# Rework of the output tail: post-norm gain applied on VectorE straight from PSUM, squares moved to the gate buffer, one fused final step per row tile

A Trainium2 kernel in raw Bass, reviewed for correctness before it was run.

## The reference

~~~python
import jax, jax.numpy as jnp
from jax import lax
import numpy as np
D_MODEL = 1024
BATCH = 1
SEQ = 2048
DEPTH = 1
D_CONV = D_MODEL
CONV_WIDTH = 3
HEAD_DIM = 64
N_HEADS = D_MODEL // HEAD_DIM
N_KV_HEADS = 2
GROUP = N_HEADS // N_KV_HEADS
D_ATTN = N_HEADS * HEAD_DIM
D_KV = N_KV_HEADS * HEAD_DIM
WINDOW = 128
BLOCK = WINDOW
ROPE_THETA = 10000.0
RMS_EPS = 1e-6
SPLITS = (D_CONV, D_CONV, D_CONV, D_CONV, D_ATTN, D_KV, D_KV, D_ATTN, D_MODEL, D_MODEL)
D_IN = int(sum(SPLITS))
SPLIT_IDX = [int(s) for s in np.cumsum(SPLITS)[:-1]]
kernel_name = "hybrid_shortconv_swa_sink_gated_merge"
def rmsnorm(x, g):
    xf = x.astype(jnp.float32)
    y = xf * lax.rsqrt(jnp.mean(xf * xf, axis=-1, keepdims=True) + RMS_EPS)
    return (y * g.astype(jnp.float32)).astype(x.dtype)
def short_gated_conv(xc, bg, cg, w_conv):
    u = cg * xc
    t = u.shape[1]
    u_pad = jnp.pad(u, ((0, 0), (CONV_WIDTH - 1, 0), (0, 0)))
    y = w_conv[0] * u_pad[:, 0:t]
    for tap in range(1, CONV_WIDTH):
        y = y + w_conv[tap] * u_pad[:, tap:tap + t]
    return bg * y
def rope(z, positions):
    inv_freq = ROPE_THETA ** (-jnp.arange(0, HEAD_DIM, 2, dtype=jnp.float32) / HEAD_DIM)
    ang = positions.astype(jnp.float32)[:, None] * inv_freq[None, :]
    cos = jnp.cos(ang)[:, None, :]
    sin = jnp.sin(ang)[:, None, :]
    zf = z.astype(jnp.float32)
    z1, z2 = zf[..., :HEAD_DIM // 2], zf[..., HEAD_DIM // 2:]
    out = jnp.concatenate([z1 * cos - z2 * sin, z2 * cos + z1 * sin], axis=-1)
    return out.astype(z.dtype)
def sliding_window_attention(q, k, v, sinks):
    b, t = q.shape[0], q.shape[1]
    nblk = t // BLOCK
    qb = q.reshape(b, nblk, BLOCK, N_KV_HEADS, GROUP, HEAD_DIM).transpose(1, 0, 2, 3, 4, 5)
    def band(z):
        zb = z.reshape(b, nblk, BLOCK, N_KV_HEADS, HEAD_DIM)
        prev = jnp.concatenate([jnp.zeros_like(zb[:, :1]), zb[:, :-1]], axis=1)
        return jnp.concatenate([prev, zb], axis=2).transpose(1, 0, 2, 3, 4)
    kb, vb = band(k), band(v)
    qi = jnp.arange(BLOCK)[:, None]
    kj = jnp.arange(2 * BLOCK)[None, :]
    in_band = (kj > qi) & (kj <= qi + BLOCK)
    sink = sinks.astype(jnp.float32).reshape(N_KV_HEADS, GROUP, 1, 1)
    scale = HEAD_DIM ** -0.5
    def one_block(args):
        blk, qblk, kblk, vblk = args
        logits = jnp.einsum('bqkgd,bskd->bkgqs', qblk, kblk).astype(jnp.float32) * scale
        valid = in_band & (kj >= BLOCK - blk * BLOCK)
        logits = jnp.where(valid, logits, -jnp.inf)
        m = jnp.maximum(jnp.max(logits, axis=-1, keepdims=True), sink)
        p = jnp.exp(logits - m)
        denom = jnp.sum(p, axis=-1, keepdims=True) + jnp.exp(sink - m)
        probs = (p / denom).astype(vblk.dtype)
        return jnp.einsum('bkgqs,bskd->bqkgd', probs, vblk)
    out = lax.map(one_block, (jnp.arange(nblk), qb, kb, vb))
    return out.transpose(1, 0, 2, 3, 4, 5).reshape(b, t, D_ATTN)
def hybrid_layer(x, g_pre, g_post, w_in, w_conv, sinks, w_proj_conv, w_proj_attn, w_out):
    b, t, _ = x.shape
    h = rmsnorm(x, g_pre)
    proj = jnp.einsum('btd,de->bte', h, w_in)
    xc, bg, cg, zc, q, k, v, za, ga, gb = jnp.split(proj, SPLIT_IDX, axis=-1)
    ua = jax.nn.silu(zc) * short_gated_conv(xc, bg, cg, w_conv)
    ya = jnp.einsum('btc,cd->btd', ua, w_proj_conv)
    positions = jnp.arange(t)
    q = rope(q.reshape(b, t, N_HEADS, HEAD_DIM), positions)
    k = rope(k.reshape(b, t, N_KV_HEADS, HEAD_DIM), positions)
    v = v.reshape(b, t, N_KV_HEADS, HEAD_DIM)
    ub = jax.nn.silu(za) * sliding_window_attention(q, k, v, sinks)
    yb = jnp.einsum('bta,ad->btd', ub, w_proj_attn)
    merged = jax.nn.sigmoid(ga) * ya + jax.nn.sigmoid(gb) * yb
    y = jnp.einsum('btd,de->bte', merged, w_out)
    return x + rmsnorm(y, g_post)
def setup_inputs(seed: int = 0) -> dict:
    key = jax.random.key(seed)
    ks = jax.random.split(key, 10)
    f32 = jnp.float32
    x = jax.random.normal(ks[0], (BATCH, SEQ, D_MODEL), f32)
    g_pre = 1.0 + 0.05 * jax.random.normal(ks[1], (DEPTH, D_MODEL), f32)
    g_post = 1.0 + 0.05 * jax.random.normal(ks[2], (DEPTH, D_MODEL), f32)
    w_in = jax.random.normal(ks[3], (DEPTH, D_MODEL, D_IN), f32) * D_MODEL ** -0.5
    w_conv = jax.random.normal(ks[4], (DEPTH, CONV_WIDTH, D_CONV), f32) * CONV_WIDTH ** -0.5
    sinks = 0.5 * jax.random.normal(ks[5], (DEPTH, N_HEADS), f32)
    w_proj_conv = jax.random.normal(ks[6], (DEPTH, D_CONV, D_MODEL), f32) * D_CONV ** -0.5
    w_proj_attn = jax.random.normal(ks[7], (DEPTH, D_ATTN, D_MODEL), f32) * D_ATTN ** -0.5
    w_out = jax.random.normal(ks[8], (DEPTH, D_MODEL, D_MODEL), f32) * D_MODEL ** -0.5
    return {"x": x, "g_pre": g_pre, "g_post": g_post, "w_in": w_in, "w_conv": w_conv,
            "sinks": sinks, "w_proj_conv": w_proj_conv, "w_proj_attn": w_proj_attn, "w_out": w_out}
def reference(x, g_pre, g_post, w_in, w_conv, sinks, w_proj_conv, w_proj_attn, w_out):
    for layer in range(DEPTH):
        x = hybrid_layer(x, g_pre[layer], g_post[layer], w_in[layer], w_conv[layer], sinks[layer],
                         w_proj_conv[layer], w_proj_attn[layer], w_out[layer])
    return x
_drawn_inputs = setup_inputs
def setup_inputs(seed=0):
    import zlib
    import numpy as np
    out = dict(_drawn_inputs(seed))
    spreads = {}
    factors = {'sinks': 8.0}
    for name, (base, spread) in spreads.items():
        noise = np.random.default_rng([zlib.crc32(name.encode()), seed]).standard_normal(out[name].shape)
        drawn = base * np.exp(spread * noise) if base else spread * noise
        out[name] = __import__('jax').numpy.asarray(drawn.astype(out[name].dtype))
    for name, factor in factors.items():
        out[name] = (out[name] * factor).astype(out[name].dtype)
    return out
~~~

## The kernel before

This version passed the check below.

Parts that the change does not touch are left out, as marked.

~~~python
from contextlib import ExitStack
import numpy as np
import concourse.bass as bass
from concourse import mybir
F32 = mybir.dt.float32
F32R = mybir.dt.float32r
ACT = mybir.ActivationFunctionType
ALU = mybir.AluOpType
P = 128
SEQ, D = 2048, 1024
KT = D // P
T = 512
NQ = SEQ // T
TT = T // P
HEADS, HD, KVH = 16, 64, 2
UNIT_HEADS = 4
GROUPS = HEADS // UNIT_HEADS
UNITS = TT * GROUPS
EPS = 1e-6
MASKED = -1e30
KV, Q, ZA, GATES, CONV, YA, YB, Y, PAIRS = 0, 1, 5, 9, 17, 33, 37, 41, 45
JOBS = 2 * PAIRS
SLABS = 4
LEAD = 2
ROPED = 1 + HEADS // 2
def build(nc, x, wjobs, g_pre, g_post, w_conv, sinks, tables, masks, out):
    ctx = ExitStack()
    with ctx:
        def sbuf(name, shape, dtype=F32):
            return ctx.enter_context(nc.sbuf_tensor(name, shape, dtype))
        def psum(name, shape):
            return ctx.enter_context(nc.psum_tensor(name, shape, F32))
        def sem(name):
            return ctx.enter_context(nc.semaphore(name))
# ... lines 35 to 70 left out
            return ap.bitcast(F32)
        prob = [work[:, i * 2 * T:(i + 1) * 2 * T].rearrange("p (h k) -> p h k", h=UNIT_HEADS)
                for i in range(2)]
        c_in, c_y, c_gate = (work[:, i * T:(i + 1) * T] for i in range(3))
        c_u = work[:, 3 * T:4 * T + 2]
        xs = gpost = work[:, 0:D]
        v_raw = gb[:, 0, :]
        rot = [gb[:, 1 + i, :] for i in range(2)]
        qr = [gb[:, (3, 6)[i], :] for i in range(2)]
        silu_tmp = [gb[:, 4 + i, :] for i in range(2)]
        def token_rows(tensor):
            return tensor.rearrange("p (t a) n -> p t (a n)", t=TT)
        x_first, x_last, y_out = token_rows(za[:, :, :]), token_rows(ga), token_rows(gb)
        y_right, y_squares = za[:, 0:TT, :], za[:, TT:2 * TT, :]
        y_scaled_row = work[:, D:2 * D]
        pt_hi = [m_hi[:, 2 * i:2 * i + 2, :] for i in range(2)]
        pt_lo = [m_lo[:, 2 * i:2 * i + 2, :] for i in range(2)]
        gemm_ps = psum("gemm_ps", [P, 2, T])
        gemm = [gemm_ps[:, k, :] for k in range(2)]
        left_ps = psum("left_ps", [P, TT, T])
        s_flat, t_flat = (left_ps[:, 2 * i:2 * i + 2, :].rearrange("p k t -> p (k t)") for i in range(2))
        s_ps = s_flat.rearrange("p (h k) -> p h k", h=UNIT_HEADS)
        t_ps = t_flat.rearrange("p (c n) -> p c n", n=P)
        ov_ps = psum("ov_ps", [P, 2, T])
        o_flat = ov_ps[:, 0, :]
        o_ps = o_flat.rearrange("p (h t) -> p h t", h=UNIT_HEADS)
        v_ps = ov_ps[:, 1, :].rearrange("p (b g d) -> p b g d", b=TT, g=KVH)
# ... lines 98 to 146 left out
        halo_in = sem("halo_in")
        tap_done = sem("tap_done")
        z_sig = sem("z_sig")
        ua_mixed = sem("ua_mixed")
        ua_hi_ready = sem("ua_hi_ready")
        ua_ready = sem("ua_ready")
        merge_sig = sem("merge_sig")
        merged = sem("merged")
        m_hi_ready = sem("m_hi_ready")
        m_ready = sem("m_ready")
        tail_loaded = sem("tail_loaded")
        y_mean = sem("y_mean")
        y_moved = sem("y_moved")
        y_msq = sem("y_msq")
        y_rstd = sem("y_rstd")
        y_scaled = sem("y_scaled")
        y_summed = sem("y_summed")
        y_added = sem("y_added")
        out_stored = sem("out_stored")
        N_CONSTS = 4 * 16
        def done(q, pair, k):
            return q * 2 * JOBS + pair * 4 + 2 * k + 2
        def freed(q, pair):
            return q * (Y + 1) + pair + 1
        def loaded(q, pair):
            return q * PAIRS + pair + 1
        def unit(q, u):
            return q * UNITS + u + 1
        def steps(i):
            last = isinstance(i, int)
# ... lines 177 to 181 left out
        def _(sp):
            for t in range(TT):
                sp.dma_start(x_first[:, t, :], x[t * P:(t + 1) * P, :]).then_inc(x_first_loaded[t], 16)
                if t == 0:
                    sp.dma_start(gpre[:, :], g_pre.broadcast_to([P, D])).then_inc(gain_loaded, 16)
                    sp.dma_start(ident[:, :], masks[:, 0:P]).then_inc(gain_loaded, 16)
            for k in range(2):
                sp.dma_start(w_raw[:, k, :], wjobs[k]).then_inc(w_loaded[k], 16)
            sp.dma_start(band[:, :, :], masks[:, P:3 * P].rearrange("p (a k) -> p a k", a=2)).then_inc(consts_loaded, 16)
            sp.dma_start(mask[:, :, :], masks[:, 3 * P:5 * P].rearrange("p (a k) -> p a k", a=2)).then_inc(consts_loaded, 16)
            sp.dma_start(taps[:, :, :], w_conv).then_inc(consts_loaded, 16)
            sp.dma_start(sink[:, :], sinks.broadcast_to([P, HEADS])).then_inc(consts_loaded, 16)
            def load_pair(q, pair, nxt):
                for k in range(2):
                    sp.wait_ge(w_lo_ready, done(q, pair, k))
                    sp.dma_start(w_raw[:, k, :], wjobs[2 * nxt + k]).then_inc(w_loaded[k], 16)
            def loads(q, first, end):
                with sp.Fori(first, end) as pair:
                    load_pair(q, pair, pair + 1)
            def load_rope(q):
                sp.dma_start(rope[:, :, :], tables[q].rearrange("p (a t) -> p a t", a=2)).then_inc(rope_loaded, 16)
            def quarter(q, last):
                loads(q, 0, YA)
                if not last:
                    sp.wait_ge(roped, (q + 1) * ROPED)
                    load_rope(q + 1)
                if last:
                    loads(q, YA, Y + 1)
                else:
                    with sp.Fori(0, TT) as t:
                        load_pair(q, YA + 2 * t, YA + 2 * t + 1)
                        sp.wait_ge(ua_ready, KT * (q + 1))
                        sp.wait_ge(h_transposed, TT * (q + 1) + t)
                        sp.dma_start(xs, x[bass.ds((q + 1) * T + t * P, P), :]).then_inc(xs_loaded, 16)
                        load_pair(q, YA + 2 * t + 1, YA + 2 * t + 2)
                    load_pair(q, Y, Y + 1)
                sp.wait_ge(m_ready, KT * (q + 1))
                if not last:
                    sp.wait_ge(h_transposed, TT * (q + 2))
                sp.dma_start(x_last, x[bass.ds(q * T, T), :].rearrange("(t p) d -> p t d", p=P)).then_inc(tail_loaded, 16)
                sp.dma_start(gpost, g_post.broadcast_to([P, D])).then_inc(tail_loaded, 16)
                loads(q, Y + 1, PAIRS - 1)
                if not last:
                    load_pair(q, PAIRS - 1, 0)
            load_rope(0)
            with sp.Fori(0, NQ - 1) as q:
                quarter(q, False)
            quarter(NQ - 1, True)
        @block.tensor
        def _(pe):
            def job(q, pair, k, hi, lo, tiles=None, per_quarter=KT, first=False):
                if tiles is not None:
                    pe.wait_ge(tiles, per_quarter * (q + 1) - 1)
                if not first:
                    pe.wait_ge(bank_free[k], freed(q, pair) - 1)
                for kt in range(KT):
                    if kt % (KT // 2) == 0:
                        pe.wait_ge(w_lo_ready, done(q, pair, k) - 1 + kt // (KT // 2))
                    if kt == KT - 1 and tiles is not None:
                        pe.wait_ge(tiles, per_quarter * (q + 1))
                    for n, (w, moving) in enumerate(((w_lo[k], hi), (w_hi[k], lo), (w_hi[k], hi))):
                        ins = nc.tensor.matmul(gemm[k][:, :], w[:, kt, :], moving[:, kt, :],
                                               start=kt == 0 and n == 0, stop=kt == KT - 1 and n == 2)
                    if kt % (KT // 2) == KT // 2 - 1:
                        ins.then_inc(half_job, 1)
            def jobs(q, first, end, *operand):
                with pe.Fori(first, end) as pair:
# ... lines 249 to 251 left out
            ub = (qu[:, 0:HEADS:2, :], qu[:, 1:HEADS:2, :])
            def transpose_h(ready, src, dst, read=0):
                pe.wait_ge(x_normed, ready)
                if read:
                    pe.wait_ge(h_ready, read)
                for c in range(KT):
                    ins = nc.tensor.transpose(dst[:, c, :], src[:, c * P:(c + 1) * P], ident[:, :])
                ins.then_inc(h_transposed, 1)
            def scores(q, u):
                b, g = divmod(u, GROUPS)
                if u == 0:
                    pe.wait_ge(rope_lo, (q + 1) * ROPED)
                if u > 0:
                    pe.wait_ge(scores_used, unit(q, u) - 1)
# ... lines 266 to 270 left out
            def transpose_p(q, u):
                pe.wait_ge(probs_ready, unit(q, u))
                for part in range(2):
                    for head in range(UNIT_HEADS):
                        ins = nc.tensor.transpose(t_ps[:, UNIT_HEADS * part + head, :],
                                                  prob[u % 2][:, head, part * P:(part + 1) * P], ident[:, :])
                ins.then_inc(pt_ready, 1)
            def values(q, u):
                b, g = divmod(u, GROUPS)
                pe.wait_ge(pt_lo_ready, unit(q, u))
                if u > 0:
                    pe.wait_ge(o_added, unit(q, u) - 1)
                if u == 0:
                    pe.wait_ge(v_ready, q + 1)
                for n in range(4):
                    part, pt = n // 2, (pt_lo, pt_hi)[n % 2][u % 2]
                    ins = nc.tensor.matmul(o_flat, vv[:, b + part, g // 2, :],
                                           pt[:, part, :], start=n == 0, stop=n == 3)
                ins.then_inc(o_ready, 1)
            def output_job(q, j, last):
                half, slab = divmod(j, SLABS)
                pair, k = Y + j // 2, j % 2
                w = [w_part[k][:, :, :].rearrange("p (a c) n -> p a (c n)", a=2) for w_part in (w_hi, w_lo)]
                pe.wait_ge(w_lo_ready, done(q, pair, k) - 1)
                if half == 0:
                    pe.wait_ge(m_ready, q * KT + 2 * slab + 2)
                if j == SLABS:
                    for parity in range(2):
                        pe.wait_ge(bank_free[parity], freed(q, Y - 1))
                for t in range(TT):
                    bank = right_ps[t] if half else left_ps[:, t, :]
                    if j == 0 and t == 2 and not last:
                        pe.wait_ge(h_ready, TT * (q + 2))
                    for a in range(2):
                        if t == 0 and a == 1:
                            pe.wait_ge(w_lo_ready, done(q, pair, k))
                        for n, (m_part, w_part) in enumerate(((m_lo, w[0]), (m_hi, w[1]), (m_hi, w[0]))):
                            ins = nc.tensor.matmul(bank, m_part[:, 2 * slab + a, t * P:(t + 1) * P], w_part[:, a, :],
                                                   start=slab == 0 and a == 0 and n == 0,
                                                   stop=slab == SLABS - 1 and a == 1 and n == 2)
                    if t % 2 == 1:
                        ins.then_inc(half_job, 1)
            def head(q, before):
                pe.wait_ge(h_ready, TT * (q + 1))
                for k in range(2):
                    job(q, KV, k, *h, first=before is None)
                jobs(q, Q, ZA, *h)
                if before is not None:
                    pe.wait_ge(y_moved, 2 * (before + 1))
                pe.wait_ge(bank_free[1], freed(q, KV))
                for b in range(TT):
                    ins = nc.tensor.transpose(v_ps[:, b, :, :].rearrange("p g d -> p (g d)"),
                                              v_raw[:, b * P:(b + 1) * P], ident[:, :])
                ins.then_inc(v_transposed, 1)
                for k in range(2):
                    job(q, ZA, k, *h)
            def quarter(q, last):
                jobs(q, ZA + 1, GATES - 1, *h)
                job(q, GATES - 1, 0, *h)
                scores(q, 0)
                job(q, GATES - 1, 1, *h)
# ... lines 332 to 352 left out
                if not last:
                    head(q + 1, q)
            pe.wait_ge(gain_loaded, 2 * 16)
            for t in range(TT):
                transpose_h(t + 1, x_first[:, t, :], row_tiles[t])
# ... lines 358 to 362 left out
        def _(act):
            def copy(dst, src):
                return nc.scalar.activation(dst, src, ACT.Copy)
            def rotate(q, pair, k):
                act.wait_ge(half_job, done(q, pair, k))
                for a in range(4):
                    b = a ^ 1
                    ins = copy(rot[k][32 * b:32 * b + 32, :], gemm[k][32 * a:32 * a + 32, :])
                ins.then_inc(rot_ready, 1)
            def q_hi(q, n, k, head):
                act.wait_ge(roped, q * ROPED + n + 1)
                copy(qu[0:HD, head, :], qr[k][0:HD, :])
                copy(qu[HD:P, head + 1, :], qr[k][HD:P, :]).then_inc(rope_hi, 1)
            def exps(q, u, k):
                act.wait_ge(negmax_ready, unit(q, u))
# ... lines 378 to 381 left out
            def split_p(q, u, k):
                act.wait_ge(pt_ready, unit(q, u))
                copy(pt_hi[k], t_flat.rearrange("p (a n) -> p a n", a=2)).then_inc(pt_hi_ready, 1)
            def move_o(q, u):
                act.wait_ge(o_ready, unit(q, u))
                copy(otmp[0:HD, :, :], o_ps[HD:P, 0:UNIT_HEADS:2, :])
                copy(otmp[HD:P, :, :], o_ps[0:HD, 1:UNIT_HEADS:2, :]).then_inc(o_moved, 1)
            def ub_hi(q, u, b, g):
                act.wait_ge(ub_gated, unit(q, u))
# ... lines 391 to 393 left out
                nc.scalar.activation(gates[:, row, :], gates[:, row, :], ACT.Sigmoid).then_inc(merge_sig, 1)
            def yb_hi(q, tile):
                act.wait_ge(merged, q * KT + tile + 1)
                act.wait_ge(half_job, done(q, YB, 0))
                copy(m_hi[:, tile, :], gb[:, tile, :]).then_inc(m_hi_ready, 1)
            def input_squares(n):
                act.wait_ge(xs_loaded, 16 * (n - TT + 1))
                act.wait_ge(h_ready, n)
                nc.scalar.activation(t_flat, xs, ACT.Square, scale=D ** -0.5, accum_out=mean[:, 0:1]).then_inc(x_mean, 1)
            def input_hi(n, t, src):
                act.wait_ge(h_transposed, n + 1)
                copy(h_hi[:, :, bass.ds(t * P, P)], src).then_inc(h_hi_ready, 1)
            def squares_y(src, t, column):
                nc.scalar.activation(y_squares[:, t, :], src, ACT.Square, scale=D ** -0.5,
                                     accum_out=mean[:, column:column + 1]).then_inc(y_mean, 1)
            def store_rows(n, row):
                act.dma_start(out[bass.ds(n * P, P), :], row).then_inc(out_stored, 16)
            def attention_gate(q, pair, k):
                act.wait_ge(half_job, done(q, pair, k))
                nc.scalar.activation(silu_tmp[k], gemm[k][:, :], ACT.Sigmoid).then_inc(gate_sig, 1)
            def store_y(n, row):
                act.wait_ge(y_summed, n + 1)
                store_rows(n, row)
            def head(q, before):
                rotate(q, KV, 0)
                act.wait_ge(half_job, done(q, KV, 1))
                copy(v_raw, gemm[1][:, :]).then_inc(bank_free[1], 1)
                act.wait_ge(kv_carried, q + 1)
                act.wait_ge(roped, q * ROPED + 1)
                for g in range(KVH):
                    for half in range(2):
                        ins = copy(kk[HD * half:HD * (half + 1), g, 0, P:P + T], qr[0][HD * g:HD * (g + 1), :])
                ins.then_inc(rope_hi, 1)
                rotate(q, Q, 0)
                rotate(q, Q, 1)
# ... lines 429 to 436 left out
                act.wait_ge(v_transposed, q + 1)
                copy(vv[:, 1:1 + TT, :, 0:HD], v_ps[:, :, :, :]).then_inc(v_hi_ready, 1)
                attention_gate(q, ZA, 0)
                q_hi(q, 2 * TT, 1, HEADS - 2)
# ... lines 441 to 443 left out
            def conv_c(q, c):
                act.wait_ge(half_job, done(q, CONV + 2 * c, 0))
                copy(c_in, gemm[0][:, :]).then_inc(bank_free[0], 1)
            def conv_gate(q, c):
                act.wait_ge(half_job, done(q, CONV + 2 * c + 1, 1))
                nc.scalar.activation(c_gate, gemm[1][:, :], ACT.Sigmoid).then_inc(z_sig, 1)
                act.wait_ge(ua_mixed, q * KT + c + 1)
                copy(m_hi[:, c, :], c_y).then_inc(ua_hi_ready, 1)
            def quarter(q, last):
# ... lines 453 to 482 left out
                with act.Fori(1, KT) as c:
                    act.wait_ge(bank_free[1], freed(q, CONV + 2 * c - 1))
                    conv_c(q, c)
                    conv_gate(q, c)
                for first, row, evac in ((YA, 0, False), (YB, KT, True)):
# ... lines 488 to 492 left out
                    else:
                        with act.Fori(0, TT // 2) as i:
                            n = TT * (q + 1) + (first - YA) // 2 + i
                            for k in range(4):
                                merge_sigmoid(row + 4 * i + k)
                                if evac:
                                    yb_hi(q, 4 * i + k)
                                if k == 0:
                                    input_squares(n)
                                if k == 2:
                                    input_hi(n, (first - YA) // 2 + i, t_ps[:, :, :])
                act.wait_ge(half_job, done(q, Y + 1, 1))
                for t in range(TT):
                    squares_y(left_ps[:, t, :], t, TT + t)
                act.wait_ge(y_mean, q * 2 * TT + TT)
                for t in range(TT):
                    if t % 2 == 0:
                        act.wait_ge(half_job, done(q, PAIRS - 1, 1) - 1 + t // 2)
                    squares_y(right_ps[t], t, 2 * TT + t)
                    if not last:
                        copy(y_right[:, t, :], right_ps[t]).then_inc(bank_free[t] if t < 2 else y_moved, 1)
                if not last:
                    head(q + 1, q)
                else:
                    for t in (1, 0, 2, 3):
                        if t == 0:
                            act.wait_ge(y_added, 1)
                        else:
                            act.wait_ge(y_summed, q * TT + t)
                        store_rows(q * TT + t, y_out[:, t, :])
                act.wait_ge(out_stored, (q + 1) * TT * 16)
            def first_squares(t):
                act.wait_ge(x_first_loaded[t], 16)
                nc.scalar.activation(y_out[:, t, :], x_first[:, t, :], ACT.Square, scale=D ** -0.5,
                                     accum_out=mean[:, t:t + 1]).then_inc(x_mean, 1)
            first_squares(0)
            first_squares(1)
            input_hi(0, 0, row_tiles[0])
            for t in range(2, TT):
                first_squares(t)
            for t in range(1, TT):
                input_hi(t, t, row_tiles[t])
            head(0, None)
            with act.Fori(0, NQ - 1) as q:
                quarter(q, False)
            quarter(NQ - 1, True)
        @block.vector
        def _(dve):
            def mult(dst, a, b):
                return nc.vector.tensor_tensor(dst, a, b, ALU.mult)
            def minus(dst, a, b):
# ... lines 544 to 551 left out
            def next_weights(q, pair, k):
                dve.wait_ge(half_job, done(q, pair, k))
                split_weights(loaded(q, pair) + 1, k)
            def add_rope(q, pair, k, n):
                dve.wait_ge(rot_ready, q * ROPED + n + 1)
                mult(qr[k], gemm[k][:, :], rope[:, 0, :]).then_inc(bank_free[k], 1)
            def finish_rope(q, pair, k, n):
                dve.wait_ge(rot_scaled, q * ROPED + n + 1)
                dve.wait_ge(bank_free[k], freed(q, pair))
                nc.vector.tensor_add(qr[k], qr[k], rot[k]).then_inc(roped, 1)
            def q_lo(q, n, k, head):
                dve.wait_ge(rope_hi, q * ROPED + n + 1)
# ... lines 564 to 581 left out
            def denominators(q, u, k):
                dve.wait_ge(exp_done, unit(q, u))
                nc.vector.tensor_add(denom[:, k, :], rowsum[:, k, :], sinkd[:, k, :]).then_inc(denom_ready, 1)
                dve.wait_ge(denom_ready, unit(q, u))
                nc.vector.reciprocal(rden[:, k, :], denom[:, k, :]).then_inc(rden_ready, 1)
            def split_p(q, u, k):
                dve.wait_ge(pt_hi_ready, unit(q, u))
                minus(pt_lo[k], t_flat.rearrange("p (a n) -> p a n", a=2), f32(pt_hi[k])).then_inc(pt_lo_ready, 1)
            def gate_o(q, u, b, g):
# ... lines 591 to 596 left out
                dve.wait_ge(o_added, unit(q, u))
                mult(att[:, :, :], att[:, :, :], za[:, 2 * g:2 * g + 2, bass.ds(b * P, P)]).then_inc(ub_gated, 1)
            def ub_lo(q, u, b, g):
                dve.wait_ge(ub_hi_ready, unit(q, u))
                row, cols = UNIT_HEADS * g, bass.ds(b * P, P)
                minus(qu[:, row + 1:row + UNIT_HEADS:2, cols], att[:, :, :], f32(qu[:, row:row + UNIT_HEADS:2, cols]))\
                    .then_inc(ub_ready, 1)
            def norm_input(n, src, column):
                dve.wait_ge(x_rstd, n + 1)
                nc.vector.scalar_tensor_tensor(src, src, rstd[:, column:column + 1], gpre[:, :], ALU.mult, ALU.mult)\
                    .then_inc(x_normed, 1)
            def input_lo(n, t, src):
                dve.wait_ge(h_hi_ready, n + 1)
                minus(h_lo[:, :, bass.ds(t * P, P)], src, f32(h_hi[:, :, bass.ds(t * P, P)])).then_inc(h_ready, 1)
            def merge_a(q, pair, k, tile):
                next_weights(q, pair, k)
                dve.wait_ge(merge_sig, 2 * KT * q + tile + 1)
                mult(ga[:, tile, :], gemm[k][:, :], ga[:, tile, :]).then_inc(bank_free[k], 1)
            def merge_b(q, pair, k, tile):
                next_weights(q, pair, k)
                dve.wait_ge(merge_sig, 2 * KT * q + KT + tile + 1)
                mult(gb[:, tile, :], gemm[k][:, :], gb[:, tile, :]).then_inc(bank_free[k], 1)
                dve.wait_ge(bank_free[k], freed(q, pair))
                nc.vector.tensor_add(gb[:, tile, :], gb[:, tile, :], ga[:, tile, :]).then_inc(merged, 1)
                dve.wait_ge(m_hi_ready, q * KT + tile + 1)
                minus(m_lo[:, tile, :], gb[:, tile, :], f32(m_hi[:, tile, :])).then_inc(m_ready, 1)
            def scale_y(left, right, t, scaled):
                for half, src in ((0, left), (1, right)):
                    cols = slice(half * T, (half + 1) * T)
                    ins = nc.vector.scalar_tensor_tensor(scaled[:, cols], src, rstd[:, bass.ds(TT + t, 1)],
                                                         gpost[:, cols], ALU.mult, ALU.mult)
                ins.then_inc(y_scaled, 1)
            def add_x(n, t, scaled, total):
                dve.wait_ge(y_scaled, n + 1)
                nc.vector.tensor_add(total, scaled, x_last[:, t, :]).then_inc(y_summed, 1)
            def finish_y(before, t):
                dve.wait_ge(y_rstd, before + 1)
                dve.wait_ge(y_moved, 2 * (before + 1))
                scale_y(left_ps[:, t, :], y_right[:, t, :], t, y_scaled_row)
                add_x(before * TT + t, t, y_scaled_row, x_last[:, t, :])
            def attention_gate(q, i, k):
                dve.wait_ge(gate_sig, q * KT + 2 * i + k + 1)
                mult(za[:, 2 * i + k, :], gemm[k][:, :], silu_tmp[k]).then_inc(bank_free[k], 1)
            def head(q, before):
                nc.vector.tensor_copy(kk[:, :, :, 0:P], f32(kk[:, :, :, T:T + P]))
                nc.vector.tensor_copy(vv[:, 0, :, :], f32(vv[:, TT, :, :])).then_inc(kv_carried, 1)
                next_weights(q, KV, 0)
                dve.wait_ge(rope_loaded, 16 * (q + 1))
                add_rope(q, KV, 0, 0)
                next_weights(q, KV, 1)
                finish_rope(q, KV, 0, 0)
                next_weights(q, Q, 0)
                dve.wait_ge(rope_hi, q * ROPED + 1)
                for g in range(KVH):
                    own = slice(HD * g, HD * (g + 1))
                    for half in range(2):
                        ins = minus(kk[HD * half:HD * (half + 1), g, 1, P:P + T], qr[0][own, :],
                                    f32(kk[own, g, 0, P:P + T]))
                ins.then_inc(rope_lo, 1)
                dve.wait_ge(rope_lo, q * ROPED + 1)
                add_rope(q, Q, 0, 1)
                next_weights(q, Q, 1)
                finish_rope(q, Q, 0, 1)
                add_rope(q, Q, 1, 2)
                if before is not None:
                    dve.wait_ge(tail_loaded, 32 * (before + 1))
                    finish_y(before, 0)
                with dve.Fori(1, TT) as i:
                    next_weights(q, Q + i, 0)
                    q_lo(q, 2 * i - 1, 0, 4 * i - 4)
                    finish_rope(q, Q + i - 1, 1, 2 * i)
                    dve.wait_ge(rope_lo, q * ROPED + 2 * i)
                    add_rope(q, Q + i, 0, 2 * i + 1)
                    next_weights(q, Q + i, 1)
                    q_lo(q, 2 * i, 1, 4 * i - 2)
                    finish_rope(q, Q + i, 0, 2 * i + 1)
                    dve.wait_ge(rope_lo, q * ROPED + 2 * i + 1)
                    add_rope(q, Q + i, 1, 2 * i + 2)
# ... lines 675 to 686 left out
            def conv_taps(q, c):
                pair, tap = CONV + 2 * c, 3 * (q * KT + c)
                nc.vector.tensor_copy(c_u[:, 0:2], halo[:, c, :]).then_inc(halo_in, 1)
                dve.wait_ge(bank_free[0], freed(q, pair))
                mult(c_u[:, 2:T + 2], gemm[1][:, :], c_in).then_inc(bank_free[1], 1)
                dve.wait_ge(halo_in, q * KT + c + 1)
                dve.wait_ge(bank_free[1], freed(q, pair))
                nc.vector.tensor_scalar(c_y, c_u[:, 0:T], taps[:, c, 0:1], None, ALU.mult).then_inc(tap_done, 1)
                nc.vector.tensor_copy(halo[:, c, :], c_u[:, T:T + 2])
                dve.wait_ge(tap_done, tap + 1)
# ... lines 697 to 713 left out
            def quarter(q, last):
# ... lines 715 to 729 left out
                def attention_step(i):
                    for g, pair, more_scores, more_transposes in steps(i):
                        u, k = GROUPS * i + g, g % 2
                        if more_scores:
                            scale_scores(q, u + LEAD, k, (g + LEAD) % GROUPS)
                            if g + LEAD == GROUPS - 1:
                                nc.vector.tensor_copy(mask[:, 0, :], band[:, 0, :]).then_inc(mask_full, 1)
                        gate_o(q, u, i, g)
                        if more_transposes:
# ... lines 739 to 755 left out
                        with dve.Fori(0, KT // 2) as i:
                            for k in range(2):
                                merge(q, first + i, k, 2 * i + k)
                    else:
                        with dve.Fori(0, TT // 2) as i:
                            n = TT * (q + 1) + (first - YA) // 2 + i
                            for k in range(4):
                                if k == 2:
                                    norm_input(n, xs, 0)
                                if k == 3:
                                    input_lo(n, (first - YA) // 2 + i, t_ps[:, :, :])
                                merge(q, first + 2 * i + k // 2, k % 2, 4 * i + k)
                if last:
                    with dve.Fori(Y, PAIRS - 1) as pair:
                        for k in range(2):
                            next_weights(q, pair, k)
                else:
                    with dve.Fori(Y, PAIRS) as pair:
                        for k in range(2):
                            next_weights(q, pair, k)
                if not last:
                    head(q + 1, q)
                    return
                dve.wait_ge(tail_loaded, 32 * (q + 1))
                for t in range(TT):
                    if t % 2 == 0:
                        dve.wait_ge(y_rstd, q + 1 + t // 2)
                    scale_y(left_ps[:, t, :], right_ps[t], t, y_out[:, t, :])
                    if t > 0:
                        add_x(q * TT + t, t, y_out[:, t, :], y_out[:, t, :])
            nc.vector.memset(halo[:, :, :], 0.0)
            nc.vector.memset(kk[:, :, :, T:T + P].bitcast(F32), 0.0)
            nc.vector.memset(vv[:, TT, :, :].bitcast(F32), 0.0).then_inc(kv_zeroed, 1)
            dve.wait_ge(gain_loaded, 2 * 16)
            def first_norm(t):
                norm_input(t, x_first[:, t, :], t)
            first_norm(0)
            first_norm(1)
            input_lo(0, 0, row_tiles[0])
            for t in range(2, TT):
                first_norm(t)
            split_weights(1, 0)
# ... lines 798 to 807 left out
        def _(pool):
            def split_weights(before, k):
                for half in range(2):
                    lo, hi = half * KT // 2, (half + 1) * KT // 2
                    pool.wait_ge(w_hi_ready, before + half + 1)
                    nc.gpsimd.tensor_tensor(w_lo[k][:, lo:hi, :],
                                            w_raw[:, k, lo * P:hi * P].rearrange("p (c n) -> p c n", n=P),
# ... lines 815 to 821 left out
            def scale_rot(q, n, k):
                pool.wait_ge(rot_ready, q * ROPED + n + 1)
                nc.gpsimd.tensor_tensor(rot[k], rot[k], rope[:, 1, :], ALU.mult).then_inc(rot_scaled, 1)
            def normalise(q, u, k):
                pool.wait_ge(rden_ready, unit(q, u))
                nc.gpsimd.tensor_tensor(prob[k], prob[k],
                                        rden[:, k, :].unsqueeze(2).broadcast_to([P, UNIT_HEADS, 2 * P]),
# ... lines 829 to 859 left out
            def quarter(q, last):
# ... lines 861 to 880 left out
                else:
                    with pool.Fori(0, TT) as t:
                        next_weights(q, YA + 2 * t, 0)
                        inverse_root(0, TT * (q + 1) + t, x_mean, x_msq, x_rstd)
                        next_weights(q, YA + 2 * t, 1)
                        next_weights(q, YA + 2 * t + 1, 0)
                        next_weights(q, YA + 2 * t + 1, 1)
                    next_pairs(q, Y, PAIRS)
                    head(q + 1, q)
                    return
                inverse_roots_y(2 * TT * q + TT + 2, q, 0, 2)
                inverse_roots_y(2 * TT * (q + 1), q + 1, 2, TT)
                pool.wait_ge(y_scaled, q * TT + 1)
                nc.gpsimd.tensor_tensor(y_out[:, 0, :], y_out[:, 0, :], x_last[:, 0, :], ALU.add).then_inc(y_added, 1)
            nc.gpsimd.memset(root_consts[:, 0:1], -0.5)
            nc.gpsimd.memset(root_consts[:, 1:2], EPS).then_inc(root_consts_set, 1)
            pool.wait_ge(root_consts_set, 1)
            for t in range(TT):
                inverse_root(t, t, x_mean, x_msq, x_rstd)
            for k in range(2):
                split_weights(2 * k, k)
            head(0, None)
            with pool.Fori(0, NQ - 1) as q:
                quarter(q, False)
            quarter(NQ - 1, True)
def weight_tiles(w_in, w_proj_conv, w_proj_attn, w_out):
# ... lines 907 to 929 left out
def kernel(x, g_pre, g_post, w_in, w_conv, sinks, w_proj_conv, w_proj_attn, w_out):
# ... lines 931 to 943 left out
    args = [nc.dram_tensor(name, a.shape, F32, kind="ExternalInput").ap() for name, a in arrays.items()]
    out = nc.dram_tensor("out", (SEQ, D), F32, kind="ExternalOutput").ap()
# ... lines 946 to 949 left out
~~~

## The change

The change takes the copies of the right output half off ScalarE. VectorE multiplies both halves of `y` by `g_post` straight out of PSUM into `za` while ScalarE accumulates the squares. Once `rstd` is known, one `scalar_tensor_tensor` per token tile scales the row and adds the residual in place in `x_last`. The scratch for squares moves to `gb`, the final GpSimd add disappears, and all quarters store from `x_last`.

~~~diff
--- before.py
+++ after.py
@@ -79,11 +79,10 @@
         qr = [gb[:, (3, 6)[i], :] for i in range(2)]
         silu_tmp = [gb[:, 4 + i, :] for i in range(2)]
         def token_rows(tensor):
             return tensor.rearrange("p (t a) n -> p t (a n)", t=TT)
-        x_first, x_last, y_out = token_rows(za[:, :, :]), token_rows(ga), token_rows(gb)
-        y_right, y_squares = za[:, 0:TT, :], za[:, TT:2 * TT, :]
-        y_scaled_row = work[:, D:2 * D]
+        x_first, x_last, y_gained = token_rows(za[:, :, :]), token_rows(ga), token_rows(za[:, :, :])
+        squares = gb
         pt_hi = [m_hi[:, 2 * i:2 * i + 2, :] for i in range(2)]
         pt_lo = [m_lo[:, 2 * i:2 * i + 2, :] for i in range(2)]
         gemm_ps = psum("gemm_ps", [P, 2, T])
         gemm = [gemm_ps[:, k, :] for k in range(2)]
@@ -155,14 +154,13 @@
         m_hi_ready = sem("m_hi_ready")
         m_ready = sem("m_ready")
         tail_loaded = sem("tail_loaded")
         y_mean = sem("y_mean")
-        y_moved = sem("y_moved")
+        y_left_gained = sem("y_left_gained")
+        y_right_gained = sem("y_right_gained")
         y_msq = sem("y_msq")
         y_rstd = sem("y_rstd")
-        y_scaled = sem("y_scaled")
         y_summed = sem("y_summed")
-        y_added = sem("y_added")
         out_stored = sem("out_stored")
         N_CONSTS = 4 * 16
         def done(q, pair, k):
             return q * 2 * JOBS + pair * 4 + 2 * k + 2
@@ -217,10 +215,10 @@
                     load_pair(q, Y, Y + 1)
                 sp.wait_ge(m_ready, KT * (q + 1))
                 if not last:
                     sp.wait_ge(h_transposed, TT * (q + 2))
+                sp.dma_start(gpost, g_post.broadcast_to([P, D])).then_inc(tail_loaded, 16)
                 sp.dma_start(x_last, x[bass.ds(q * T, T), :].rearrange("(t p) d -> p t d", p=P)).then_inc(tail_loaded, 16)
-                sp.dma_start(gpost, g_post.broadcast_to([P, D])).then_inc(tail_loaded, 16)
                 loads(q, Y + 1, PAIRS - 1)
                 if not last:
                     load_pair(q, PAIRS - 1, 0)
             load_rope(0)
@@ -315,9 +313,9 @@
                 for k in range(2):
                     job(q, KV, k, *h, first=before is None)
                 jobs(q, Q, ZA, *h)
                 if before is not None:
-                    pe.wait_ge(y_moved, 2 * (before + 1))
+                    pe.wait_ge(y_right_gained, 2 * (before + 1))
                 pe.wait_ge(bank_free[1], freed(q, KV))
                 for b in range(TT):
                     ins = nc.tensor.transpose(v_ps[:, b, :, :].rearrange("p g d -> p (g d)"),
                                               v_raw[:, b * P:(b + 1) * P], ident[:, :])
@@ -402,10 +400,10 @@
                 nc.scalar.activation(t_flat, xs, ACT.Square, scale=D ** -0.5, accum_out=mean[:, 0:1]).then_inc(x_mean, 1)
             def input_hi(n, t, src):
                 act.wait_ge(h_transposed, n + 1)
                 copy(h_hi[:, :, bass.ds(t * P, P)], src).then_inc(h_hi_ready, 1)
-            def squares_y(src, t, column):
-                nc.scalar.activation(y_squares[:, t, :], src, ACT.Square, scale=D ** -0.5,
+            def squares_y(src, column):
+                nc.scalar.activation(squares[:, column - TT, :], src, ACT.Square, scale=D ** -0.5,
                                      accum_out=mean[:, column:column + 1]).then_inc(y_mean, 1)
             def store_rows(n, row):
                 act.dma_start(out[bass.ds(n * P, P), :], row).then_inc(out_stored, 16)
             def attention_gate(q, pair, k):
@@ -502,29 +500,22 @@
                                 if k == 2:
                                     input_hi(n, (first - YA) // 2 + i, t_ps[:, :, :])
                 act.wait_ge(half_job, done(q, Y + 1, 1))
                 for t in range(TT):
-                    squares_y(left_ps[:, t, :], t, TT + t)
-                act.wait_ge(y_mean, q * 2 * TT + TT)
+                    squares_y(left_ps[:, t, :], TT + t)
                 for t in range(TT):
                     if t % 2 == 0:
                         act.wait_ge(half_job, done(q, PAIRS - 1, 1) - 1 + t // 2)
-                    squares_y(right_ps[t], t, 2 * TT + t)
-                    if not last:
-                        copy(y_right[:, t, :], right_ps[t]).then_inc(bank_free[t] if t < 2 else y_moved, 1)
+                    squares_y(right_ps[t], 2 * TT + t)
                 if not last:
                     head(q + 1, q)
                 else:
-                    for t in (1, 0, 2, 3):
-                        if t == 0:
-                            act.wait_ge(y_added, 1)
-                        else:
-                            act.wait_ge(y_summed, q * TT + t)
-                        store_rows(q * TT + t, y_out[:, t, :])
+                    for t in range(TT):
+                        store_y(q * TT + t, x_last[:, t, :])
                 act.wait_ge(out_stored, (q + 1) * TT * 16)
             def first_squares(t):
                 act.wait_ge(x_first_loaded[t], 16)
-                nc.scalar.activation(y_out[:, t, :], x_first[:, t, :], ACT.Square, scale=D ** -0.5,
+                nc.scalar.activation(token_rows(squares)[:, t, :], x_first[:, t, :], ACT.Square, scale=D ** -0.5,
                                      accum_out=mean[:, t:t + 1]).then_inc(x_mean, 1)
             first_squares(0)
             first_squares(1)
             input_hi(0, 0, row_tiles[0])
@@ -619,22 +610,18 @@
                 dve.wait_ge(bank_free[k], freed(q, pair))
                 nc.vector.tensor_add(gb[:, tile, :], gb[:, tile, :], ga[:, tile, :]).then_inc(merged, 1)
                 dve.wait_ge(m_hi_ready, q * KT + tile + 1)
                 minus(m_lo[:, tile, :], gb[:, tile, :], f32(m_hi[:, tile, :])).then_inc(m_ready, 1)
-            def scale_y(left, right, t, scaled):
-                for half, src in ((0, left), (1, right)):
-                    cols = slice(half * T, (half + 1) * T)
-                    ins = nc.vector.scalar_tensor_tensor(scaled[:, cols], src, rstd[:, bass.ds(TT + t, 1)],
-                                                         gpost[:, cols], ALU.mult, ALU.mult)
-                ins.then_inc(y_scaled, 1)
-            def add_x(n, t, scaled, total):
-                dve.wait_ge(y_scaled, n + 1)
-                nc.vector.tensor_add(total, scaled, x_last[:, t, :]).then_inc(y_summed, 1)
-            def finish_y(before, t):
-                dve.wait_ge(y_rstd, before + 1)
-                dve.wait_ge(y_moved, 2 * (before + 1))
-                scale_y(left_ps[:, t, :], y_right[:, t, :], t, y_scaled_row)
-                add_x(before * TT + t, t, y_scaled_row, x_last[:, t, :])
+            def gain_left(t):
+                mult(y_gained[:, t, 0:T], left_ps[:, t, :], gpost[:, 0:T]).then_inc(y_left_gained, 1)
+            def gain_right(q, t, last):
+                if not last:
+                    dve.wait_ge(y_mean, (2 * q + 1) * TT + t + 1)
+                mult(y_gained[:, t, T:D], right_ps[t], gpost[:, T:D])\
+                    .then_inc(bank_free[t] if t < 2 else y_right_gained, 1)
+            def finish_y(q, t):
+                nc.vector.scalar_tensor_tensor(x_last[:, t, :], y_gained[:, t, :], rstd[:, bass.ds(TT + t, 1)],
+                                               x_last[:, t, :], ALU.mult, ALU.add).then_inc(y_summed, 1)
             def attention_gate(q, i, k):
                 dve.wait_ge(gate_sig, q * KT + 2 * i + k + 1)
                 mult(za[:, 2 * i + k, :], gemm[k][:, :], silu_tmp[k]).then_inc(bank_free[k], 1)
             def head(q, before):
@@ -658,9 +645,10 @@
                 next_weights(q, Q, 1)
                 finish_rope(q, Q, 0, 1)
                 add_rope(q, Q, 1, 2)
                 if before is not None:
-                    dve.wait_ge(tail_loaded, 32 * (before + 1))
+                    dve.wait_ge(y_rstd, before + 1)
+                    dve.wait_ge(y_right_gained, 2 * (before + 1))
                     finish_y(before, 0)
                 with dve.Fori(1, TT) as i:
                     next_weights(q, Q + i, 0)
                     q_lo(q, 2 * i - 1, 0, 4 * i - 4)
@@ -764,26 +752,36 @@
                                     norm_input(n, xs, 0)
                                 if k == 3:
                                     input_lo(n, (first - YA) // 2 + i, t_ps[:, :, :])
                                 merge(q, first + 2 * i + k // 2, k % 2, 4 * i + k)
-                if last:
-                    with dve.Fori(Y, PAIRS - 1) as pair:
-                        for k in range(2):
-                            next_weights(q, pair, k)
-                else:
-                    with dve.Fori(Y, PAIRS) as pair:
-                        for k in range(2):
-                            next_weights(q, pair, k)
+                with dve.Fori(Y, Y + SLABS // 2) as pair:
+                    for k in range(2):
+                        next_weights(q, pair, k)
+                dve.wait_ge(tail_loaded, 32 * (q + 1))
+                for t in range(TT):
+                    gain_left(t)
+                    if t < 3 and not (last and t >= 2):
+                        next_weights(q, Y + (SLABS + t) // 2, t % 2)
+                dve.wait_ge(half_job, done(q, PAIRS - 1, 1) - 1)
+                gain_right(q, 0, last)
+                gain_right(q, 1, last)
                 if not last:
+                    next_weights(q, PAIRS - 1, 1)
+                    for t in range(2, TT):
+                        gain_right(q, t, last)
                     head(q + 1, q)
                     return
-                dve.wait_ge(tail_loaded, 32 * (q + 1))
                 for t in range(TT):
-                    if t % 2 == 0:
-                        dve.wait_ge(y_rstd, q + 1 + t // 2)
-                    scale_y(left_ps[:, t, :], right_ps[t], t, y_out[:, t, :])
-                    if t > 0:
-                        add_x(q * TT + t, t, y_out[:, t, :], y_out[:, t, :])
+                    if t == 0:
+                        dve.wait_ge(bank_free[1], freed(q, Y))
+                        dve.wait_ge(y_rstd, q + 1)
+                    if t == 2:
+                        dve.wait_ge(half_job, done(q, PAIRS - 1, 1))
+                        for late in range(2, TT):
+                            gain_right(q, late, last)
+                        dve.wait_ge(y_right_gained, 2 * (q + 1))
+                        dve.wait_ge(y_rstd, q + 2)
+                    finish_y(q, t)
             nc.vector.memset(halo[:, :, :], 0.0)
             nc.vector.memset(kk[:, :, :, T:T + P].bitcast(F32), 0.0)
             nc.vector.memset(vv[:, TT, :, :].bitcast(F32), 0.0).then_inc(kv_zeroed, 1)
             dve.wait_ge(gain_loaded, 2 * 16)
@@ -889,10 +887,8 @@
                     head(q + 1, q)
                     return
                 inverse_roots_y(2 * TT * q + TT + 2, q, 0, 2)
                 inverse_roots_y(2 * TT * (q + 1), q + 1, 2, TT)
-                pool.wait_ge(y_scaled, q * TT + 1)
-                nc.gpsimd.tensor_tensor(y_out[:, 0, :], y_out[:, 0, :], x_last[:, 0, :], ALU.add).then_inc(y_added, 1)
             nc.gpsimd.memset(root_consts[:, 0:1], -0.5)
             nc.gpsimd.memset(root_consts[:, 1:2], EPS).then_inc(root_consts_set, 1)
             pool.wait_ge(root_consts_set, 1)
             for t in range(TT):
~~~

## The check

The check is the build for the chip, then a run in the instruction-level simulator with its race detector on. The run must end, and the outputs must be finite and agree with the reference within bounds. The ways it can end:

A. it passes
B. a data race: two accesses to the same memory (SBUF, PSUM or DRAM) that nothing orders, a PSUM bank conflict among them
C. a semaphore race: a wait that different increments can meet, or an increment or clear that is not ordered with a wait and can change what the wait sees
D. deadlock or hang: instructions wait on each other for ever, whether the build finds the cycle, the simulator stops, or the run times out
E. NaN or inf turns up in an output or on the way
F. wrong values: finite, but they differ from the reference by more than the check allows
G. a read of memory that was never written or still holds another tile's data, or an access out of bounds
H. the build refuses the kernel: no space, an operand or instruction that the hardware rules do not allow, or a check of the builder such as low-precision accumulation
I. the chip stops the program with an error

## The review, before the run

**PSUM output banks (highest risk).**
- After `half_job >= done(q, Y + 1, 1)`, ScalarE runs `squares_y(left_ps[:, t, :], TT + t)` on four banks.
- VectorE passes the same `half_job` value in `next_weights(q, Y + 1, 1)`. It then waits only for `tail_loaded` before `gain_left(0)` reads the first of the same four banks.
- Nothing orders the two engines. `gain_left` has no wait on `y_mean`, and `y_left_gained` is incremented but no changed line waits on it.
- `gain_right` waits for `y_mean` only under `if not last`. In the last quarter both engines are released by `done(q, PAIRS - 1, 1) - 1` and read `right_ps[0]` together. The same holds for banks 2 and 3.
- Both accesses are reads, so no bytes are overwritten. The Trainium skill's PSUM page, however, counts a ScalarE read against a VectorE read of one bank and quadrant as a collision that returns wrong data.
- The earlier version had no such pair here. Its `scale_y` came after `y_rstd`, and so after the squares of the banks it read.

**Reuse of PSUM by PE.** Safe.
- Non-last `gain_right(t)` waits for `(2q+1)*4 + t + 1`, which is the (8q+5+t)-th square. `bank_free` and `y_right_gained` therefore cover both readers.
- `bank_free[k]` gets 41 increments from pairs plus one gain. That is 42 per quarter, matching `freed(q + 1, KV) - 1 = 42(q + 1)`.
- `y_right_gained` gets 2 per quarter, matching `2 * (before + 1)`.

**`gb` as squares scratch.** Safe.
- Its old readers finish before `m_ready`, which PE awaits before the `half_job` that releases ScalarE.
- The eight columns use eight distinct rows, so the dropped `y_mean` wait between the halves is not needed.
- `rot[0]`, `v_raw` and `silu_tmp` are rewritten on ScalarE after a chain: `y_mean`, `gain_right`, `bank_free`, PE, `half_job`.
- `qr` is written by VectorE after it has seen `8q + 8`.

**`za` as `y_gained`.** Safe.
- Row t is tiles 2t and 2t+1, and the attention readers are long finished.
- Non-last `finish_y` follows the wait on `y_right_gained`. That increment comes from the last gain, so in-order completion covers the left gains too.
- In the last quarter, `bank_free[1] >= freed(q, Y)` covers tiles 0 and 1, and `y_right_gained >= 2 * (q + 1)` covers tiles 2 and 3.
- The use of `bass.ds(TT + t, 1)` suggests that the later calls sit in the Q loop, before `attention_gate` rewrites `za`. Those lines are omitted.

**`x_last`, `gpost`, stores.** Safe.
- Two DMAs give 32 per quarter, and VectorE waits for `32 * (q + 1)` before the first gain. Swapping the DMA order changes nothing.
- `y_summed` now gets 4 in every quarter, matching `store_y(q * TT + t, ...)`. `out_stored` still totals 64 per quarter.

**Weight splits and deadlock.** Safe.
- The loop covers pairs Y and Y+1. The gains then interleave (Y+2, 0) and (Y+2, 1), and non-last also (Y+3, 0) and (Y+3, 1). This is the old set.
- Jobs 6 and 7 need the splits issued after `gain_left(0)` and `gain_left(1)`, which need the tail load, SP's weight loads and jobs 4 and 5. SP issues the tail before the remaining weight loads, so there is no cycle.
- `y_rstd` still reaches q+1 and q+2 in the last quarter.

**Operands and numerics.** Each gain has one PSUM input and one SBUF input, all fp32. `finish_y` is elementwise in place with all operands at partition 0. Multiplying by the gain before `rstd` changes only rounding.

**Least trust:** `gain_left`, and `gain_right` with `last`, against `squares_y`. No line orders them. The open question is whether the detector counts two reads of one PSUM bank as a conflict.

Chances: A 0.43, B 0.49, C 0.02, D 0.02, E 0.01, F 0.01, G 0.01, H 0.01, I 0.00.

Forecast: B.

## The result

The version failed with a data race.

~~~text
PsumBankConflict: PSUM bank conflict (core 0): DVE READ(left_ps) and the earlier Activation READ(left_ps) both use PSUM bank 2, partitions 0-31, and nothing orders them: the earlier instruction is Activation instruction #291 and engine DVE is only synchronized with Activation instructions through #290. Two engines may not access one 2048-byte PSUM bank within the same 32-partition quadrant at the same time, reads included and whether or not their bytes overlap (here partitions 0-127 on Activation and 0-127 on DVE): the bank is one single-ported RAM per partition and the hardware does not arbitrate. On trn2 the NEFF runs to completion and NRT reports TRAINIUM_NC_ERROR_TYPE_PSUM_COLLISION (NRT_EXEC_COMPLETED_WITH_ERR, code 1004), a colliding read can return corrupted data and a colliding Activation or DVE write is mostly dropped; measured for every pairing of a PE write, an Activation read or write and a DVE read or write in one block, clean across quadrants and across banks. Order the two with a semaphore wait, or put them on different banks. (neuron-cc's scheduler fences such pairs, in a pass concourse does not run; Tile serializes the accesses to each PSUM bank.)
Prior Instruction I-4804 : ACT Activation wait:S[half_job]>=R[Activation_tmp_4801] out=[dt.float32@gates_set+4096:[[8192, 128], [1, 512]], dt.float32@mean_set+4:[[12, 128], [1, 1]]] in=[dt.float32@left_ps_set:[[2048, 128], [1, 512]], 0, 0.03125, 0] func=ActivationFunctionType.Square  update:S[y_mean]++1
Current Instruction I-6637 : DVE TensorTensor wait:S[tail_loaded]>=R[DVE_tmp_6634] out=[dt.float32@za_set:[[4096, 128], [1, 512]]] in=[dt.float32@left_ps_set:[[2048, 128], [1, 512]], dt.float32@work_set:[[2050, 128], [1, 512]]] op=AluOpType.mult  update:S[y_left_gained]++1
~~~

## The repair

A later version passed the same check. Against the failing version:

~~~diff
--- before.py
+++ after.py
@@ -605,23 +605,23 @@
                 mult(ga[:, tile, :], gemm[k][:, :], ga[:, tile, :]).then_inc(bank_free[k], 1)
             def merge_b(q, pair, k, tile):
                 next_weights(q, pair, k)
                 dve.wait_ge(merge_sig, 2 * KT * q + KT + tile + 1)
                 mult(gb[:, tile, :], gemm[k][:, :], gb[:, tile, :]).then_inc(bank_free[k], 1)
                 dve.wait_ge(bank_free[k], freed(q, pair))
                 nc.vector.tensor_add(gb[:, tile, :], gb[:, tile, :], ga[:, tile, :]).then_inc(merged, 1)
                 dve.wait_ge(m_hi_ready, q * KT + tile + 1)
                 minus(m_lo[:, tile, :], gb[:, tile, :], f32(m_hi[:, tile, :])).then_inc(m_ready, 1)
-            def gain_left(t):
+            def gain_left(q, t):
+                dve.wait_ge(y_mean, 2 * q * TT + t + 1)
                 mult(y_gained[:, t, 0:T], left_ps[:, t, :], gpost[:, 0:T]).then_inc(y_left_gained, 1)
-            def gain_right(q, t, last):
-                if not last:
-                    dve.wait_ge(y_mean, (2 * q + 1) * TT + t + 1)
+            def gain_right(q, t):
+                dve.wait_ge(y_mean, (2 * q + 1) * TT + t + 1)
                 mult(y_gained[:, t, T:D], right_ps[t], gpost[:, T:D])\
                     .then_inc(bank_free[t] if t < 2 else y_right_gained, 1)
             def finish_y(q, t):
                 nc.vector.scalar_tensor_tensor(x_last[:, t, :], y_gained[:, t, :], rstd[:, bass.ds(TT + t, 1)],
                                                x_last[:, t, :], ALU.mult, ALU.add).then_inc(y_summed, 1)
             def attention_gate(q, i, k):
                 dve.wait_ge(gate_sig, q * KT + 2 * i + k + 1)
                 mult(za[:, 2 * i + k, :], gemm[k][:, :], silu_tmp[k]).then_inc(bank_free[k], 1)
             def head(q, before):
@@ -752,38 +752,36 @@
                                     norm_input(n, xs, 0)
                                 if k == 3:
                                     input_lo(n, (first - YA) // 2 + i, t_ps[:, :, :])
                                 merge(q, first + 2 * i + k // 2, k % 2, 4 * i + k)
                 with dve.Fori(Y, Y + SLABS // 2) as pair:
                     for k in range(2):
                         next_weights(q, pair, k)
                 dve.wait_ge(tail_loaded, 32 * (q + 1))
                 for t in range(TT):
-                    gain_left(t)
+                    gain_left(q, t)
                     if t < 3 and not (last and t >= 2):
                         next_weights(q, Y + (SLABS + t) // 2, t % 2)
-                dve.wait_ge(half_job, done(q, PAIRS - 1, 1) - 1)
-                gain_right(q, 0, last)
-                gain_right(q, 1, last)
+                gain_right(q, 0)
+                gain_right(q, 1)
                 if not last:
                     next_weights(q, PAIRS - 1, 1)
                     for t in range(2, TT):
-                        gain_right(q, t, last)
+                        gain_right(q, t)
                     head(q + 1, q)
                     return
                 for t in range(TT):
                     if t == 0:
                         dve.wait_ge(bank_free[1], freed(q, Y))
                         dve.wait_ge(y_rstd, q + 1)
                     if t == 2:
-                        dve.wait_ge(half_job, done(q, PAIRS - 1, 1))
                         for late in range(2, TT):
-                            gain_right(q, late, last)
+                            gain_right(q, late)
                         dve.wait_ge(y_right_gained, 2 * (q + 1))
                         dve.wait_ge(y_rstd, q + 2)
                     finish_y(q, t)
             nc.vector.memset(halo[:, :, :], 0.0)
             nc.vector.memset(kk[:, :, :, T:T + P].bitcast(F32), 0.0)
             nc.vector.memset(vv[:, TT, :, :].bitcast(F32), 0.0).then_inc(kv_zeroed, 1)
             dve.wait_ge(gain_loaded, 2 * 16)
             def first_norm(t):
                 norm_input(t, x_first[:, t, :], t)
~~~

## Why

**The fault.** The second instruction in the message matches `gain_left(0)`. It is a `mult` that writes the start of `za_set`, reads the start of `left_ps_set` and the start of `work_set` (`gpost`), and updates `y_left_gained`. The first matches `squares_y(left_ps[:, t, :], TT + t)` with t = 0: a Square that reads the start of `left_ps_set` and accumulates into `mean_set+4`, which is column TT = 4. Bank 2 fits too: `gemm_ps` takes two banks, so `left_ps[:, 0, :]` comes next.

Both engines are released by the same event. ScalarE waits with `act.wait_ge(half_job, done(q, Y + 1, 1))`, which is 180q + 42·4 + 4 = 180q + 172. VectorE waits for that value in `next_weights(q, pair, k)` at the end of `dve.Fori(Y, Y + SLABS // 2)`. It then waits only for `dve.wait_ge(tail_loaded, 32 * (q + 1))`, which SP's DMAs raise. From there VectorE may read the bank before, during or after the Square.

ScalarE does not wait for VectorE either: no changed line waits on `y_left_gained`. The tool says the same: VectorE is synchronized with ScalarE through #290, and the Square is #291. That fits VectorE's last news of ScalarE being `m_hi_ready`, from the `yb_hi` copy just before the squares.

Both accesses are reads, so no bytes are overwritten. The checker's rule is about one bank and quadrant at a time, reads included. The earlier version kept it, because `scale_y` read `left_ps` only after `y_rstd`.

By the code, tiles 1 to 3 of `gain_left` are open in the same way. So are the right banks in the last quarter, where `if not last:` skips the `y_mean` wait. There, `y_rstd >= q + 1` comes after the gains of tiles 0 and 1, and does not cover the squares of tiles 2 and 3. The run stopped at the first pair, so these pairs were not reported.

**The repair.** Two changes cure it.
- `dve.wait_ge(y_mean, 2 * q * TT + t + 1)` in `gain_left`. `squares_y` raises `y_mean` eight times a quarter, left tiles first, so left tile t is increment 8q + t + 1. The wait ends only when that bank's Square has finished.
- The `y_mean` wait in `gain_right`, now unconditional. Right tile t is increment 8q + 5 + t, so the last quarter is covered as well.

This is real ordering between the two instructions, not a silenced check. Overlap across banks remains: ScalarE may square tile t + 1 while VectorE gains tile t.

The other lines are tidying. The two dropped `half_job` waits are implied: ScalarE passed those same values before the squares that `gain_right` now waits for. The `last` argument has no further use, and `gain_left` takes `q` only to compute its wait.

**Not settled.** The register operands in the waits point to the looped body of `quarter`, but the message does not name the trip. Whether the numbers would have come out right is not shown. Whether the `gain_left` wait alone would have passed is not run.

## On a chip

It can do harm on trn2 when the two reads overlap in time. The Trainium skill's PSUM page records ScalarE-read against VectorE-read of one bank and quadrant raising `PSUM_COLLISION` (status 1004), with colliding readers mostly getting wrong data. The tool message gives the same status and says that a colliding read can return corrupted data. Nothing shown measures whether these two instructions would overlap on a given run.

## The review in hindsight

The review was right, and the deciding step was to look for a cross-engine wait rather than a write: "`gain_left` has no wait on `y_mean`, and `y_left_gained` is incremented but no changed line waits on it." It also found the missing wait in the last quarter's `gain_right`, which the repair closes and the run did not report.

One flaw lies in the weighing. It left 0.43 on a pass because of "whether the detector counts two reads of one PSUM bank as a conflict". The PSUM page it cited lists read against read among the measured collisions, and the check's race category includes bank conflicts. Those two together supported a firmer forecast.

## What to carry to other kernels

When a change makes a second engine read a PSUM bank directly, look for a semaphore wait between the two readers, even if neither writes. Two engines released by the same producer semaphore are not ordered with each other by that wait. When a wait sits under a condition such as `if not last:`, trace the skipped branch separately, and treat a new semaphore that is incremented but never waited on as a sign that an ordering may be missing.
